# A change to a kernel

A Trainium2 kernel in Tile. Each change is traced through the code before it is run; then its result is given, and at the end why.

## The inputs

From the reference program:

~~~python
D_MODEL = 1024
BATCH = 1
SEQ = 1024
DEPTH = 2
DEC_BATCH = 8
DEC_SEQ = 8
PAST_LEN = 8192
PAGE_SIZE = 128
N_PAIRS = DEPTH // 2
A_WIDTH = D_MODEL // 2
CONV_WIDTH = 3
B_WIDTH = D_MODEL // 2
HEAD_SIZE = 64
B_HEADS = B_WIDTH // HEAD_SIZE
DECAY_LORA = 64
AAA_LORA = 64
C_WIDTH = D_MODEL // 2
POOL_WINDOWS = (2, 4, 8, 16)
POOL_GROUPS = len(POOL_WINDOWS)
POOL_GROUP_DIM = C_WIDTH // POOL_GROUPS
POOL_HIST = max(POOL_WINDOWS) - 1
D_WIDTH = D_MODEL // 2
CHUNK = 128
D_GROUPS = 4
D_GROUP_DIM = D_WIDTH // D_GROUPS
SHIFT_COLS = 3 * B_WIDTH + DECAY_LORA + AAA_LORA
EVEN_COLS = 4 * A_WIDTH + SHIFT_COLS + B_WIDTH
ODD_COLS = 2 * C_WIDTH + 3 * D_WIDTH
RMS_EPS = 1e-6
LN_EPS = 1e-5
GN_EPS = 64e-5
kernel_name = "hybrid_conv_rwkv7_pool_chunkmlp_step"
_drawn_inputs = setup_inputs
def setup_inputs(seed: int = 0) -> dict:
    key = jax.random.key(seed)
    ks = jax.random.split(key, 32)
    nrm = lambda i, shape, s=1.0: s * jax.random.normal(ks[i], shape, jnp.float32)
    return {
        "x_prompt": nrm(0, (BATCH, SEQ, D_MODEL)),
        "x_sample": nrm(1, (DEC_BATCH, DEC_SEQ, D_MODEL)),
        "state_conv": nrm(2, (N_PAIRS, DEC_BATCH, CONV_WIDTH - 1, A_WIDTH)),
        "state_shift": nrm(3, (N_PAIRS, DEC_BATCH, SHIFT_COLS)),
        "state_wkv": nrm(4, (N_PAIRS, DEC_BATCH, B_HEADS, HEAD_SIZE, HEAD_SIZE), 0.3),
        "state_pool": nrm(5, (N_PAIRS, DEC_BATCH, POOL_HIST, C_WIDTH)),
        "norm_w": 1.0 + nrm(6, (DEPTH, D_MODEL), 0.1),
        "final_norm_w": 1.0 + nrm(7, (D_MODEL,), 0.1),
        "w_in_even": nrm(8, (N_PAIRS, D_MODEL, EVEN_COLS), D_MODEL ** -0.5),
        "conv_w": nrm(9, (N_PAIRS, CONV_WIDTH, A_WIDTH), CONV_WIDTH ** -0.5),
        "shift_mu": jax.random.uniform(ks[10], (N_PAIRS, SHIFT_COLS), jnp.float32),
        "w0": 0.5 + nrm(11, (N_PAIRS, B_WIDTH), 0.5),
        "w2": nrm(12, (N_PAIRS, DECAY_LORA, B_WIDTH), 0.5 * DECAY_LORA ** -0.5),
        "a0": nrm(13, (N_PAIRS, B_WIDTH), 0.1),
        "a2": nrm(14, (N_PAIRS, AAA_LORA, B_WIDTH), 0.5 * AAA_LORA ** -0.5),
        "k_k": 0.85 + nrm(15, (N_PAIRS, B_WIDTH), 0.1),
        "k_a": 1.0 + nrm(16, (N_PAIRS, B_WIDTH), 0.1),
        "r_k": nrm(17, (N_PAIRS, B_HEADS, HEAD_SIZE), 0.1),
        "gn_g": 1.0 + nrm(18, (N_PAIRS, B_WIDTH), 0.1),
        "gn_b": nrm(19, (N_PAIRS, B_WIDTH), 0.01),
        "w_out_even": nrm(20, (N_PAIRS, A_WIDTH + B_WIDTH, D_MODEL), (A_WIDTH + B_WIDTH) ** -0.5),
        "w_in_odd": nrm(21, (N_PAIRS, D_MODEL, ODD_COLS), D_MODEL ** -0.5),
        "pool_w": nrm(22, (N_PAIRS, POOL_GROUPS, POOL_GROUP_DIM, POOL_GROUP_DIM), POOL_GROUP_DIM ** -0.5),
        "pool_scale": 1.0 + nrm(23, (N_PAIRS, C_WIDTH), 0.1),
        "v_ln_g": 1.0 + nrm(24, (N_PAIRS, D_WIDTH), 0.1),
        "v_ln_b": nrm(25, (N_PAIRS, D_WIDTH), 0.01),
        "spatial_w": nrm(26, (N_PAIRS, D_GROUPS, CHUNK, CHUNK), CHUNK ** -0.5),
        "spatial_b": 1.0 + nrm(27, (N_PAIRS, D_GROUPS, CHUNK), 0.1),
        "w_out_odd": nrm(28, (N_PAIRS, C_WIDTH + D_WIDTH, D_MODEL), (C_WIDTH + D_WIDTH) ** -0.5),
    }
def setup_inputs(seed=0):
    import zlib
    import numpy as np
    out = dict(_drawn_inputs(seed))
    spreads = {}
    factors = {'gn_b': 8.0, 'v_ln_b': 5.621}
    for name, (base, spread) in spreads.items():
        noise = np.random.default_rng([zlib.crc32(name.encode()), seed]).standard_normal(out[name].shape)
        drawn = base * np.exp(spread * noise) if base else spread * noise
        out[name] = __import__('jax').numpy.asarray(drawn.astype(out[name].dtype))
    for name, factor in factors.items():
        out[name] = (out[name] * factor).astype(out[name].dtype)
    return out
~~~

## The kernel

This version passes the check below. Parts that the changes do not touch are left out, as marked.

~~~python
import numpy as np
import concourse.bass as bass
import concourse.tile as tile
from concourse import mybir
F32 = mybir.dt.float32
F32R = mybir.dt.float32r
AF = mybir.ActivationFunctionType
ALU = mybir.AluOpType
AX = mybir.AxisListType
PSUM = bass.MemoryType.PSUM
# ... lines 11 to 16 stand in the diff
RMS_EPS, LN_EPS, GN_EPS = 1e-6, 1e-5, 64e-5
PV = {}
_o = 0
for _n, _w in (("norm0", 8), ("norm1", 8), ("normf", 8), ("mu", 13), ("k_k", 4), ("k_a", 4), ("r_k", 4),
               ("a0", 4), ("gn_g", 4), ("gn_b", 4), ("cw0", 4), ("cw1", 4), ("cw2", 4),
               ("pscale", 4), ("ln_g", 4), ("ln_b", 4)):
    PV[_n] = (_o, _w)
    _o += _w
PV_W = _o
CS = {}
_o = 0
for _n, _w in (("ident", 128), ("tri", 128), ("tris", 64), ("mG", 128), ("mGs", 128), ("half", 1), ("bd", 2),
               ("bd128", 128), ("bmask", 8), ("tri128", 128), ("icnt", 64)):
# ... lines 30 to 32 left out
def constants():
# ... lines 34 to 49 left out
    put("bd128", (i[:, None] // 64 == i[None] // 64))
# ... lines 51 to 58 left out
def build(nc, tc, a):
    from contextlib import ExitStack
    ctx = ExitStack()
    def pool(name, bufs=1, space=None, es=ctx, **kw):
        if space is not None:
            kw["space"] = space
        return es.enter_context(tc.tile_pool(name=name, bufs=bufs, **kw))
    def mk(p, shape, name, bufs=1, dt=F32):
        return p.tile(list(shape), dt, name=name, tag=name, bufs=bufs)
    V, A, G, PE = nc.vector, nc.scalar, nc.gpsimd, nc.tensor
    mm, tt, stt = PE.matmul, V.tensor_tensor, V.scalar_tensor_tensor
    act = A.activation
    cpool = pool("const")
    wpool = pool("w")
    pd = pool("pd", space=PSUM)
    dr = pool("dr", space=DRAM)
    cst = mk(cpool, [128, CS_W], "cst")
    nc.scalar.dma_start(cst, a["cst"])
    pv = mk(cpool, [128, PV_W], "pv")
    nc.scalar.dma_start(pv, a["pv"])
    def C(name, rows=128):
        o, w = CS[name]
        return cst[:rows, o:o + w]
    def P(name, j):
        o, w = PV[name]
        return pv[:, o + j:o + j + 1]
    ident = C("ident")
    nhalf = mk(cpool, [128, 8], "nhalf")
    G.memset(nhalf, -0.5)
    a0h = mk(cpool, [128, 4], "a0h")
    V.tensor_scalar(a0h, pv[:, PV["a0"][0]:PV["a0"][0] + 4], 0.5, None, ALU.mult)
    kah = mk(cpool, [128, 4], "kah")
    V.tensor_scalar(kah, pv[:, PV["k_a"][0]:PV["k_a"][0] + 4], 0.5, None, ALU.mult)
    kah1 = mk(cpool, [128, 4], "kah1")
    V.tensor_scalar(kah1, pv[:, PV["k_a"][0]:PV["k_a"][0] + 4], -0.5, 1.0, ALU.mult, ALU.add)
    rkbd = mk(cpool, [128, 4, 128], "rkbd")
    kkbd = mk(cpool, [128, 4, 2], "kkbd")
    kk2 = mk(cpool, [128, 4], "kk2")
    o = PV["k_k"][0]
    tt(kk2, pv[:, o:o + 4], pv[:, o:o + 4], ALU.mult)
    for p in range(4):
        V.tensor_scalar(rkbd[:, p, :], C("bd128"), P("r_k", p), None, ALU.mult)
        V.tensor_scalar(kkbd[:, p, :], C("bd"), kk2[:, p:p + 1], None, ALU.mult)
    onesc = mk(cpool, [128, 2], "onesc")
    G.memset(onesc, 1.0)
    urgent = tc.high_priority
    ydr = {}
    x1dr = {}
    def weight(src):
        out = []
# ... lines 109 to 116 stand in the diff
            out.append((hi, lo))
        return out
    def product(ps, w, h, c0, n):
        for k in range(KT):
            wh, wl = w[k // 4]
            hh, hl = h[k]
            mm(ps, wh[:, k % 4, :], hh[:, c0:c0 + n], start=k == 0, stop=False)
            mm(ps, wh[:, k % 4, :], hl[:, c0:c0 + n], start=False, stop=False)
            mm(ps, wl[:, k % 4, :], hh[:, c0:c0 + n], start=False, stop=k == KT - 1)
    def split_to(hi, lo, x):
        A.copy(hi, x)
        tt(lo, x, hi.bitcast(F32), ALU.subtract)
    def token_rstd(acc, n, ms, psp, pname):
        ng = (n + 127) // 128
        ss = mk(psp, [128, 512], pname, 2)
        for g in range(ng):
            t = min(128, n - 128 * g)
            mm(ss[:t, g:g + 1], acc[:, 128 * g:128 * g + t], onesc[:, 0:1], start=True, stop=True)
        for g in range(ng):
            t = min(128, n - 128 * g)
            V.tensor_scalar(ms[:t, g:g + 1], ss[:t, g:g + 1], 1.0 / 1024, RMS_EPS, ALU.mult, ALU.add)
            G.tensor_tensor(ms[:t, g:g + 1], ms[:t, g:g + 1], nhalf[:t, 0:1], ALU.pow)
    def spread_rstd(ms, n, sp, psp, pname, dname="d"):
        ng = (n + 127) // 128
        rx = mk(sp, [128, 384], dname, 1).rearrange("p (g t) -> p g t", g=3)
        rt = mk(psp, [128, 512], pname, 2)
        for g in range(ng):
            t = min(128, n - 128 * g)
            V.tensor_copy(rx[:t, g, :], ms[:t, g:g + 1].broadcast_to([t, 128]))
            PE.transpose(rt[:, 128 * g:128 * g + t], rx[:t, g, :], ident[:t, :t])
        rstd = mk(sp, [128, 384], "rms_r", 1)
        A.copy(rstd[:, :n], rt[:, :n])
        return rstd
    l0, l0r = ExitStack(), ExitStack()
    ring = pool("ring", es=l0r, side="right")
    ev = pool("ev", es=l0r, side="right")
    units = pool("units", es=l0)
    rw = pool("rw", es=l0)
    pc = pool("pc", 4, space=PSUM, es=l0)
    def psum_d(n):
        t = mk(pd, [128, 512], "dn", 2)
        return t[:, :n]
    w2a = mk(cpool, [65, 512], "w2a")
    nc.scalar.dma_start(w2a, a["w2a"])
    a2t = mk(cpool, [128, 512], "a2t")
    nc.scalar.dma_start(a2t[64:128], a["a2"])
    shst = mk(cpool, [128, 13, 9], "shst")
# ... lines 164 to 194 stand in the diff
                sq = mk(ev, [128, 384], "d", 1)
                act(sq[:, :n], x[:, :n], AF.Square)
# ... lines 197 to 211 stand in the diff
            h.append((hi, lo))
        return h
    class Blk:
        pass
    def shift_tile(B, j, h):
        n = B.n
        w = weight(a["win0"][16 + j])
        ps = psum_d(n)
        product(ps, w, h, 0, n)
        q = mk(ev, [128, 385], "q", 2)
        A.copy(q[:, 1:1 + n], ps)
        if B.i == 0:
            G.memset(q[:, 0:1], 0.0)
        else:
            G.tensor_copy(q[:, 0:1], carry[:, j:j + 1])
        d = mk(ev, [128, 384], "d", 1)
        tt(d[:, :n], q[:, 0:n], q[:, 1:1 + n], ALU.subtract)
        if B.i == 0:
            tt(d[:, 0:65:8], shst[:, j, :], q[:, 1:66:8], ALU.subtract)
            G.tensor_copy(shout[:, j, 0:8], q[:, 8:65:8])
        if B.i < 2:
            G.tensor_copy(carry[:, j:j + 1], q[:, n:n + 1])
        else:
            G.tensor_copy(shout[:, j, 8:9], q[:, n:n + 1])
        return q, d
    def shifted(B, j, h, out):
        with urgent():
          q, d = shift_tile(B, j, h)
          stt(out, d[:, :B.n], P("mu", j), q[:, 1:1 + B.n], ALU.mult, ALU.add)
    def in_proj_qkv(B, h):
        n = B.n
        B.S28 = mk(ev, [128, 384], "s28")
        shifted(B, 12, h, B.S28[:, :n])
        B.tw = mk(ev, [65, 384], "tw")
        act(B.tw[0:64, :n], B.S28[0:64, :n], AF.Tanh)
        G.memset(B.tw[64:65, :n], 1.0)
        B.KS = mk(units, [128, 4, 384], "KS")
        B.R = mk(units, [128, 4, 384], "R")
        B.Vt = mk(units, [128, 4, 384], "V")
        for p in range(4):
            shifted(B, 4 + p, h, B.KS[:, p, :n])
        for p in range(4):
            shifted(B, p, h, B.R[:, p, :n])
        for p in range(4):
            shifted(B, 8 + p, h, B.Vt[:, p, :n])
    def in_proj_bz(B, h):
        n = B.n
        B.sz = mk(dr, [128, 4, 384], f"zd{B.i}")
        for p in range(4):
# ... lines 261 to 265 left out
            nc.sync.dma_start(B.sz[:, p, :n], z[:, :n])
    def mixer_a(B, h, js):
# ... lines 268 to 276 left out
        for j in js:
            ps = part(8 + j)
            ac = mk(ev, [128, 384], "ma", 3)
            with urgent():
                A.copy(ac[:, :n], ps)
            ps = part(j)
            up = mk(ev, [128, 386], "up", 1)
            cv = mk(ev, [128, 384], "ma", 3)
            with urgent():
                G.tensor_copy(up[:, 0:2], pcarry[:, j, :])
                tt(up[:, 2:2 + npr], ps[:, s0:], ac[:, s0:n], ALU.mult)
                if smp:
                    us = mk(ev, [128, 8, 10], "us", 1)
                    G.tensor_copy(us[:, :, 0:2], cvst[:, j])
                    v8 = lambda x: x.rearrange("p (b t) -> p b t", b=8)
                    tt(us[:, :, 2:10], v8(ps[:, 0:64]), v8(ac[:, 0:64]), ALU.mult)
                A.mul(cv[:, s0:n], up[:, 2:2 + npr], P("cw2", j))
                stt(cv[:, s0:n], up[:, 1:1 + npr], P("cw1", j), cv[:, s0:n], ALU.mult, ALU.add)
                stt(cv[:, s0:n], up[:, 0:npr], P("cw0", j), cv[:, s0:n], ALU.mult, ALU.add)
                G.tensor_copy(pcarry[:, j, :], up[:, npr:npr + 2])
                if B.i == 2:
                    G.tensor_copy(cvout[:, j, 8, :], up[:, npr:npr + 2])
                if smp:
                    c8 = v8(cv[:, 0:64])
                    A.mul(c8, us[:, :, 2:10], P("cw2", j))
                    stt(c8, us[:, :, 1:9], P("cw1", j), c8, ALU.mult, ALU.add)
                    stt(c8, us[:, :, 0:8], P("cw0", j), c8, ALU.mult, ALU.add)
                    G.tensor_copy(cvout[:, j, 0:8, :], us[:, :, 8:10])
            ps = part(12 + j)
            sz = mk(ev, [128, 384], "ma", 3)
            with urgent():
                act(sz[:, :n], ps, AF.Silu)
                tt(cv[:, :n], cv[:, :n], sz[:, :n], ALU.mult)
            ps = part(4 + j)
            y = mk(ev, [128, 384], "yst", 2)
            with urgent():
                tt(y[:, :n], ps, cv[:, :n], ALU.mult)
# ... lines 314 to 324 stand in the diff
    def pp():
        return mk(pc, [128, 512], "pp", 4)
    def big4(name="iv"):
        return mk(rw, [128, 32, 32], name, 2)
    def v3(x, n=4):
        return x.rearrange("p (a b) -> p a b", a=n)
    def rwkv_begin(B):
# ... lines 332 to 334 left out
        B.ng = (n - s0) // 128
        B.gl = ([(0, 64, None)] if smp else []) + [(s0 + 128 * g, 128, g) for g in range(B.ng)]
        B.i0 = 1 if smp else 0
        B.nch = 2 * B.ng + B.i0
        B.PC = mk(rw, [64, 6, 8], "PC", 2)
        B.GT, B.BK, B.AR, B.XT = {}, {}, {}, {}
        B.bon = mk(dr, [128, 4, 384], f"bn{B.i}")
        B.vd = mk(dr, [384, 512], f"vd{B.i}")
        B.yr = mk(dr, [128, 4, 384], f"yr{B.i}")
        B.dl = mk(dr, [B.nch, 8, 64, 64], f"dl{B.i}")
    def rwkv_prep(B, t0, T, g):
        cols = slice(t0, t0 + T)
        nc_ = 8 if g is None else 2
        ng_ = 1 if g is None else 2
        Lc = T // nc_
        BK = B.BK[g] = mk(units, [128, 4, 2, 2, 64], "BK", 3)
        AR = B.AR[g] = mk(units, [128, 4, 2, 2, 64], "AR", 3)
        sb, sk, sa, sr = (X[:, :, 0:ng_, q, :] for X in (BK, AR) for q in (0, 1))
        def c4(x):
            return x.rearrange("p a (c s) -> p a c s", c=nc_)
        if g is None:
            m4 = lambda x: x[:, :, 0, :].rearrange("p a (c s) -> p a c s", c=8)
        else:
            m4 = lambda x: x
        g4 = lambda x: x.rearrange("p (a c s) -> p a c s", a=4, c=ng_)
        ap = pp()
        for p in range(4):
            mm(ap[:, p * T:(p + 1) * T], a2t[64:128, p * 128:(p + 1) * 128], B.S28[64:128, cols], start=True, stop=True)
# ... lines 363 to 369 stand in the diff
            mm(ssp[:T, 2 * p:2 * p + 2], sq[:, p * T:(p + 1) * T], kkbd[:, p, :], start=True, stop=True)
# ... lines 371 to 381 stand in the diff
            mm(cum[:, p * T:(p + 1) * T], lt[:T, p * 128:(p + 1) * 128], tri, start=True, stop=True)
        Pp = mk(rw, [128, 520], "Pp", 1)[:, :4 * nc_ * (Lc + 1)].rearrange("p (a c s) -> p a c s", a=4, c=nc_)
        G.memset(Pp[:, :, :, 0:1], 1.0)
        c4p = cum[:, :4 * T].rearrange("p (a c s) -> p a c s", a=4, c=nc_)
# ... lines 386 to 399 stand in the diff
        tt(v3(kp), v3(kp), B.KS[:, :, cols], ALU.mult)
        if g is None:
            stt(sb[:, :, 0, :], sb[:, :, 0, :], 1.0, v3(kkn), ALU.add, ALU.mult)
# ... lines 403 to 414 stand in the diff
            for p in range(4):
                for e in range(2):
                    mm(gp[e][:, p * 128:(p + 1) * 128],
                       BK[64 * e:64 * e + 64, p, c, :, :].rearrange("p a s -> p (a s)"),
                       AR[64 * e:64 * e + 64, p, c, :, :].rearrange("p a s -> p (a s)"),
                       start=True, stop=True)
            for e in range(2):
                tt(GT[:, e::2, :], v3(gp[e]), m.unsqueeze(1).broadcast_to([128, 4, 128]), ALU.mult)
# ... lines 423 to 428 stand in the diff
        else:
# ... lines 430 to 435 stand in the diff
            mm(bon[:, p * T:(p + 1) * T], rkbd[:, p, :], kp[:, p * T:(p + 1) * T], start=True, stop=True)
# ... lines 437 to 442 stand in the diff
        vt = tmp()
        A.copy(vt[:T], vps[:T])
        nc.sync.dma_start(B.vd[cols, :], vt[:T])
    def rwkv_inverse(B):
        nch, i0 = B.nch, B.i0
        n8 = nch * 8
        Q = 2 * n8
        Lb = big4()
        for (t0, T, g) in B.gl:
            lo, k = (0, 1) if g is None else (i0 + 2 * g, 2)
            for b in range(2):
                nc.gpsimd.dma_start(Lb[b * n8 + 8 * lo:b * n8 + 8 * (lo + k)],
                                    B.dl[lo:lo + k, :, 32 * b:32 * b + 32, 32 * b:32 * b + 32].rearrange(
                                        "i h s t -> (i h) s t"))
        X = big4()
        G.memset(X[:Q], 0.0)
        G.memset(X[:Q].rearrange("p a b -> p (a b)")[:, 0:1024:33], 1.0)
        prod = mk(rw, [128, 256], "prod")
        for q in range(31):
            k, r = q + 1, 31 - q
            o = X[:Q, 0:k, k:32]
            pr = prod[:Q, 0:k * r].rearrange("p (k r) -> p k r", k=k)
# ... lines 465 to 472 stand in the diff
        nc.gpsimd.dma_start(B.dn.rearrange("i h k t -> (i h) k t"), Xn[:n8])
# ... lines 474 to 495 stand in the diff
            r0 = 64 * c + 32
            A.copy(qs[r0:r0 + 32], v3(qps[r0:r0 + 32, 0:256], 8))
        xps = pp()
        for c in range(2):
            r0 = 64 * c + 32
            for hd in range(8):
                mm(xps[64 * c:64 * c + 32, hd * 32:hd * 32 + 32], qs[r0:r0 + 32, hd, :], XT[r0:r0 + 32, hd, 32:64],
                   start=True, stop=True)
        for c in range(2):
# ... lines 505 to 513 stand in the diff
        t = big4("i4").rearrange("p a b -> p (a b)")
        bkT, UV = v3(t[:, 0:512], 8), v3(t[:, 512:1024], 8)
        vload(B, UV[64:128], 0 if g is None else B.gl[g + B.i0][0] + 64 * c)
        bps = pp()
        for p in range(4):
# ... lines 519 to 534 stand in the diff
        act(sq[:T], yc[:T], AF.Square)
        vs = mk(rw, [128, 8], "gvs", 1)
        V.tensor_reduce(vs[:T], v3(sq[:T], 8), AX.X, ALU.add)
# ... lines 538 to 543 stand in the diff
        y = tmp("iP", 1)[:, :4 * T]
        for p in range(4):
            s = slice(p * T, (p + 1) * T)
            act(y[:, s], ft[:, s], AF.Identity, scale=P("gn_g", p), bias=P("gn_b", p))
        tt(y, y, bz, ALU.add)
        tt(y, y, z, ALU.mult)
        nc.sync.dma_start(B.yr[:, :, t0:t0 + T], v3(y))
    def rwkv_chunk(B, g, c, parts, yps):
        l0_ = B.gl[g + B.i0][0] + 64 * c
        XT, AR, GT = B.XT[g], B.AR[g], B.GT[2 * g + c]
        lo, hi = 64 * c, 64 * c + 64
        bkT, UV = parts
        SV = state["SV"]
        if SV is None:
            SV = mk(rw, [128, 8, 64], "SV", 2)
            G.memset(SV[0:64], 0.0)
        if (g, c) == (0, 0):
            vload(B, SV[64:128], l0_)
        rps = mk(pc, [128, 512], "pch", 1)
        for hd in range(8):
# ... lines 564 to 573 stand in the diff
        for hd in range(8):
            p, e = divmod(hd, 2)
# ... lines 576 to 581 stand in the diff
        tt(SVn[0:64], s3, B.PC[:, 2 * g + c, :].unsqueeze(2).broadcast_to([64, 8, 64]), ALU.mult)
        last = (g, c) == (B.ng - 1, 1)
        if not last:
            vload(B, SVn[64:128], l0_ + 64)
        elif B.i == 2:
            nc.sync.dma_start(a["wkvp"], SVn[0:64])
        state["SV"] = SVn
    def rwkv_sample(B):
# ... lines 590 to 595 stand in the diff
            return v3(t, 8)
# ... lines 597 to 610 stand in the diff
        rq = pp()
        for hd in range(8):
# ... lines 613 to 634 stand in the diff
                hd = 2 * p + e
                ex = tmp()
                tt(v3(ex, 8), UV[:, hd:hd + 1, :].broadcast_to([128, 8, 64]),
                   C("bmask").unsqueeze(2).broadcast_to([128, 8, 64]), ALU.mult)
                mm(sp[64 * e:64 * e + 64], bkT[:, hd, :], ex, start=True, stop=True)
            tt(S0, v3(sp, 8), S0, ALU.add)
            tt(S0, S0, B.PCs[:, p, :].unsqueeze(2).broadcast_to([128, 8, 64]), ALU.mult)
            nc.sync.dma_start(a["wkvs"][2 * p:2 * p + 2].rearrange("e k b v -> (e k) b v"), S0)
    def out_proj0(B):
        n = B.n
        c0 = BLK[B.i][0]
        h = []
        for k in range(KT):
            x = mk(ev, [128, 384], "x", 2)
            nc.sync.dma_start(x[:, :n], ydr[(B.i, k)][:, :n])
            hi = mk(ring, [128, 384], "hi", RB, F32R)
            lo = mk(ring, [128, 384], "lo", RB, F32R)
            split_to(hi[:, :n], lo[:, :n], x[:, :n])
            h.append((hi, lo))
        acc = mk(ev, [128, 384], "acc")
        for t in range(8):
            w = weight(a["wout0"][t])
            ps = psum_d(n)
# ... lines 658 to 670 stand in the diff
        B.ms = mk(cpool, [128, 4], f"ms1_{B.i}")
        token_rstd(acc, n, B.ms, pd, "dn")
    Bs = []
    for i in range(3):
        B = Blk()
# ... lines 676 to 729 stand in the diff
        rwkv_inverse(b2)
    mixer_a(b2, hs[2], range(4))
    out_proj0(b0)
    out_proj0(b1)
    with boost(mark):
        recur(b2)
# ... lines 736 to 742 left out
    for k in range(KT):
        hi = mk(hp, [128, NT], "h1hi", 8, F32R)
        lo = mk(hp, [128, NT], "h1lo", 8, F32R)
        h1.append((hi, lo))
    def norm1(B):
        n, c0 = B.n, B.c0
        r = spread_rstd(B.ms, n, hp, pl, "pl", "rx")
        for k in range(KT):
            x = mk(hp, [128, 384], "xn", 3)
            nc.sync.dma_start(x[:, :n], x1dr[(B.i, k)][:, :n])
            stt(x[:, :n], x[:, :n], P("norm1", k), r[:, :n], ALU.mult, ALU.mult)
            split_to(h1[k][0][:, c0:c0 + n], h1[k][1][:, c0:c0 + n], x[:, :n])
# ... lines 755 to 761 stand in the diff
    nc.scalar.dma_start(plst, a["poolst"])
    pw = mk(e1p, [128, 4, 128], "pw")
    nc.scalar.dma_start(pw, a["pool_w"])
    ws = mk(e1p, [128, 4, 128], "ws")
    nc.scalar.dma_start(ws, a["spT"])
    wss = mk(e1p, [64, 4, 64], "wss")
    G.memset(wss, 0.0)
    for b in range(8):
        nc.scalar.dma_start(wss[8 * b:8 * b + 8, :, 8 * b:8 * b + 8], a["spT"][0:8, :, 0:8])
    tt(ws, ws, C("tri128").unsqueeze(1).broadcast_to([128, 4, 128]), ALU.mult)
    tt(wss, wss, C("tri128")[0:64, 0:64].unsqueeze(1).broadcast_to([64, 4, 64]), ALU.mult)
    cb = mk(e1p, [128, 4, 128], "cb")
    nc.scalar.dma_start(cb, a["spb"].partition_broadcast(128))
    cbs = mk(e1p, [128, 4, 64], "cbs")
    for b in range(8):
        G.tensor_copy(cbs[:, :, 8 * b:8 * b + 8], cb[:, :, 0:8])
    ones = mk(e1p, [128, 128], "ones")
    G.memset(ones, 1.0)
    ps = mk(pl, [128, 512], "pl", None)
    mm(ps, ones, ws.rearrange("p g t -> p (g t)"), start=True, stop=True)
    for g in range(4):
        stt(cb[:, g, :], ps[:, g * 128:(g + 1) * 128], P("ln_b", g), cb[:, g, :], ALU.mult, ALU.add)
    ps = mk(pl, [128, 512], "pl", None)
    mm(ps[:, 0:256], ones[0:64], wss.rearrange("p g t -> p (g t)"), start=True, stop=True)
    for g in range(4):
        stt(cbs[:, g, :], ps[:, g * 64:(g + 1) * 64], P("ln_b", g), cbs[:, g, :], ALU.mult, ALU.add)
    lng = mk(e1p, [64, 512], "lng")
    nc.scalar.dma_start(lng, a["ln_g"].partition_broadcast(64))
    lnb = mk(e1p, [64, 512], "lnb")
    nc.scalar.dma_start(lnb, a["ln_b"].partition_broadcast(64))
    def dense1(src, h, evac, bs=None):
        w = weight(src)
        for B in bs or Bs:
            ps = psum_d(B.n)
            product(ps, w, h, B.c0, B.n)
# ... lines 797 to 800 left out
    for g in range(4):
        v = big()
        dense1(a["win1"][12 + g], h1, lambda B, ps: A.copy(v[:, B.c0:B.c0 + B.n], ps))
        vt.append(v)
    MX = [big() for g in range(4)]
    for ti in range(9):
        T, c0 = (64, 0) if ti == 0 else (128, 64 + 128 * (ti - 1))
        ps = mk(pl, [128, 512], "pl", None)
        for g in range(4):
            PE.transpose(ps[:T, g * 128:(g + 1) * 128], vt[g][:, c0:c0 + T], ident)
# ... lines 811 to 831 left out
    for g in range(4):
# ... lines 833 to 865 left out
        yc = big()
        y1.append(yc)
        for B in Bs:
# ... lines 869 to 885 left out
    for k in range(KT):
        hi = mk(hp, [128, NT], "h1hi", 8, F32R)
        lo = mk(hp, [128, NT], "h1lo", 8, F32R)
# ... lines 889 to 892 left out
    def evo(t, B, ps):
        x = mk(e1p, [128, 384], "x1s", 2)
        nc.sync.dma_start(x[:, :B.n], x1dr[(B.i, t)][:, :B.n])
        xx = x2[t][:, B.c0:B.c0 + B.n]
        tt(xx, ps, x[:, :B.n], ALU.add)
        acc = accs[B.i]
        if t == 0:
            act(acc[:, :B.n], xx, AF.Square)
        else:
            sq = mk(e1p, [128, 384], "sq1", 2)
            act(sq[:, :B.n], xx, AF.Square)
            tt(acc[:, :B.n], acc[:, :B.n], sq[:, :B.n], ALU.add)
    def final(B):
        ms = mk(e1p, [128, 4], "rms_m", 2)
        token_rstd(accs[B.i], B.n, ms, pl, "pl")
        r = spread_rstd(ms, B.n, hp, pl, "pl", "rx")
        s = slice(B.c0, B.c0 + B.n)
        for k in range(KT):
            y = mk(hp, [128, 384], "xn", 3)
            stt(y[:, :B.n], x2[k][:, s], P("normf", k), r[:, :B.n], ALU.mult, ALU.mult)
            nc.sync.dma_start(a["yT"][k, :, s], y[:, :B.n])
    for bs in ((b1, b2), (b0,)):
        for t in range(8):
            dense1(a["wout1"][t], yhl, lambda B, ps: evo(t, B, ps), bs)
        for B in bs:
# ... lines 918 to 924 left out
def layout(i):
    f = lambda n: np.ascontiguousarray(np.asarray(i[n]))
    cat = np.concatenate
    ar = {}
    x = cat([f("x_sample").reshape(64, 1024), f("x_prompt").reshape(1024, 1024)], 0)
    ar["xT"] = x.T.reshape(8, 128, NT)
# ... lines 931 to 933 left out
    ar["win0"] = wt(f("w_in_even")[0])
    ar["wout0"] = wt(f("w_out_even")[0])
    ar["win1"] = wt(f("w_in_odd")[0])
    ar["wout1"] = wt(f("w_out_odd")[0])
    col = lambda v: v.reshape(-1, 128).T
    nw = f("norm_w")
    cw = f("conv_w")[0]
    ar["pv"] = cat([col(nw[0]), col(nw[1]), col(f("final_norm_w")), col(f("shift_mu")[0]), col(f("k_k")[0]),
                    col(f("k_a")[0]), col(f("r_k")[0].reshape(-1)), col(f("a0")[0]), col(f("gn_g")[0]),
                    col(f("gn_b")[0]), col(cw[0]), col(cw[1]), col(cw[2]), col(f("pool_scale")[0]),
                    col(f("v_ln_g")[0]), col(f("v_ln_b")[0])], 1)
# ... lines 945 to 951 stand in the diff
    ar["wkv"] = f("state_wkv")[0].transpose(1, 3, 0, 2)
    ar["poolst"] = f("state_pool")[0].reshape(8, 15, 4, 128).transpose(3, 2, 0, 1)
    ar["pool_w"] = f("pool_w")[0].transpose(1, 0, 2)
    ar["spT"] = f("spatial_w")[0].transpose(2, 0, 1)
    ar["spb"] = f("spatial_b")[0]
    ar["ln_g"] = f("v_ln_g")[0]
    ar["ln_b"] = f("v_ln_b")[0]
    return {k: np.ascontiguousarray(v) for k, v in ar.items()}
def results(r):
    y = r["yT"].reshape(1024, NT).T
    yp = y[64:].reshape(1, 1024, 1024)
    ys = y[:64].reshape(8, 8, 1024)
# ... lines 964 to 970 left out
    return (c(yp), c(ys), c(cv[8:].reshape(1, 1, 2, 512)), c(cv[:8].reshape(1, 8, 2, 512)),
# ... lines 972 to 974 left out
def kernel(**inputs):
    import concourse.bacc as bacc
    from concourse.bass_utils import run_bass_kernel_spmd as run
# ... lines 978 to 986 left out
~~~

## The check

Each version is built for the chip and then run in the instruction-level simulator with its race detector on. The run must end, and the outputs must be finite and agree with the reference within bounds. A version can fail by a data race, a semaphore race, a deadlock, NaN or inf, wrong values, a read of memory that it has not written, or a refusal by the build. The simulator fills memory that was never written with NaN and refuses most reads of bytes that still belong to an earlier tile. Tile gives a tile its slot at its first write; tiles of one tag take their slots in the order in which the code first writes them, while other ready work may be reordered; a deadlock over slots is found when the kernel is built. The race detector takes semaphore waits and drains, with what follows from them, as order. Queue order serves between TensorE's matmuls and transposes, except in the row-tile case below; on another engine it does not order a compute instruction's write after an earlier compute instruction's read, whatever the distance. It also counts as data races, when nothing orders them, two engines on one PSUM bank and 32-partition quadrant, reads included; two matmuls from different row tiles of one tiling mode into one bank and quadrant; and two Pool instructions in which different Q7 cores both read or both write the same 16 partitions, the cores being counted from each operand's start partition. A wait on an engine's compute instruction covers its earlier compute instructions. Most reads of SBUF or PSUM bytes last written under another tensor's name are refused, padding included.

## Change 1, to the kernel above

~~~diff
--- before.py
+++ after.py
@@ -11,6 +11,7 @@
 DRAM = bass.MemoryType.DRAM
 KT = 8
 RB = 12
+WB = 4
 NT = 1088
 BLK = ((0, 320), (320, 384), (704, 384))
 KAPPA = float(np.exp(-0.5))
@@ -109,8 +110,8 @@
         for q in range(2):
             raw = mk(wpool, [128, 4, 128], "wraw", 4)
             nc.sync.dma_start(raw, src[:, 4 * q:4 * q + 4, :])
-            hi = mk(wpool, [128, 4, 128], "whi", 3, F32R)
-            lo = mk(wpool, [128, 4, 128], "wlo", 3, F32R)
+            hi = mk(wpool, [128, 4, 128], "whi", WB, F32R)
+            lo = mk(wpool, [128, 4, 128], "wlo", WB, F32R)
             with tc.high_priority():
                 A.copy(hi, raw)
                 tt(lo, raw, hi.bitcast(F32), ALU.subtract)
@@ -164,31 +165,30 @@
     nc.scalar.dma_start(shst, a["shift"])
     cvst = mk(cpool, [128, 4, 8, 2], "cvst")
     nc.scalar.dma_start(cvst, a["conv"])
-    kkrow = mk(cpool, [128, 512], "kkrow")
-    nc.scalar.dma_start(kkrow, a["k_k"].partition_broadcast(128))
-    V.tensor_scalar(kkrow, kkrow, -1.0, None, ALU.mult)
+    kkn_ = mk(cpool, [128, 4], "kkn_")
+    V.tensor_scalar(kkn_, pv[:, PV["k_k"][0]:PV["k_k"][0] + 4], -1.0, None, ALU.mult)
     carry = mk(cpool, [128, 13], "carry")
     shout = mk(cpool, [128, 13, 9], "shout")
     cvout = mk(cpool, [128, 4, 9, 2], "cvout")
     pcarry = mk(cpool, [128, 4, 2], "pcarry")
     G.memset(pcarry, 0.0)
-    def rms_h(bi, src):
-        c0, n = BLK[bi]
+    def rms_stat(B):
+        n, c0 = B.n, B.c0
         acc = mk(ev, [128, 384], "acc")
-        xs = []
-        if bi == 0:
+        B.xs = []
+        if B.i == 0:
             for q in range(3):
                 t = mk(rw, [128, 8, 128], "GT", 6).rearrange("p a b -> p (a b)")
                 for k in range(3 * q, min(3 * q + 3, KT)):
                     x = t[:, n * (k % 3):n * (k % 3) + n]
-                    nc.sync.dma_start(x, src(k))
-                    xs.append(x)
+                    nc.sync.dma_start(x, a["xT"][k, :, c0:c0 + n])
+                    B.xs.append(x)
         for k in range(KT):
-            if bi == 0:
-                x = xs[k]
+            if B.i == 0:
+                x = B.xs[k]
             else:
                 x = mk(ev, [128, 384], "x", 2)
-                nc.sync.dma_start(x[:, :n], src(k))
+                nc.sync.dma_start(x[:, :n], a["xT"][k, :, c0:c0 + n])
             if k == 0:
                 act(acc[:, :n], x[:, :n], AF.Square)
             else:
@@ -197,15 +197,17 @@
                 tt(acc[:, :n], acc[:, :n], sq[:, :n], ALU.add)
         ms = mk(ev, [128, 4], "rms_m", 2)
         token_rstd(acc, n, ms, pd, "dn")
-        rstd = spread_rstd(ms, n, ev, pd, "dn")
+        B.rstd = spread_rstd(ms, n, ev, pd, "dn")
+    def rms_h(B):
+        n, c0 = B.n, B.c0
         h = []
         for k in range(KT):
-            if bi == 0:
-                x = xs[k]
+            if B.i == 0:
+                x = B.xs[k]
             else:
                 x = mk(ev, [128, 384], "x", 2)
-                nc.sync.dma_start(x[:, :n], src(k))
-            stt(x[:, :n], x[:, :n], P("norm0", k), rstd[:, :n], ALU.mult, ALU.mult)
+                nc.sync.dma_start(x[:, :n], a["xT"][k, :, c0:c0 + n])
+            stt(x[:, :n], x[:, :n], P("norm0", k), B.rstd[:, :n], ALU.mult, ALU.mult)
             hi = mk(ring, [128, 384], "hi", RB, F32R)
             lo = mk(ring, [128, 384], "lo", RB, F32R)
             split_to(hi[:, :n], lo[:, :n], x[:, :n])
@@ -314,11 +316,7 @@
             yd = mk(dr, [128, 384], f"yd{B.i}_{j}")
             nc.sync.dma_start(yd[:, :n], y[:, :n])
             ydr[(B.i, j)] = yd
-    XTs = []
-    for q in range(3):
-        t = mk(rw, [128, 8, 64], f"xt{q}")
-        G.memset(t, 0.0)
-        XTs.append(t)
+    XTs = [mk(rw, [128, 8, 64], f"xt{q}") for q in range(3)]
     state = {"SV": None}
     def tmp(name="tm", bufs=3):
         return mk(rw, [128, 512], name, bufs)
@@ -363,7 +361,7 @@
         for p in range(4):
             act(sb[:, p], ap[:, p * T:(p + 1) * T].rearrange("p (c s) -> p c s", c=ng_), AF.Tanh,
                 bias=a0h[:, p:p + 1], scale=0.5)
-        sq = tmp("sqk", 1)[:, :4 * T]
+        sq = tmp("kkn", 1)[:, :4 * T]
         act(v3(sq), B.KS[:, :, cols], AF.Square)
         ssp = pp()
         for p in range(4):
@@ -371,11 +369,13 @@
         rna = mk(rw, [128, 8], "rn", 2)
         V.tensor_scalar(rna[:T], ssp[:T, 0:8], 1e-24, None, ALU.max)
         G.tensor_tensor(rna[:T], rna[:T], nhalf[:T], ALU.pow)
+        yield
         lw = pp()
         mm(lw[:T], B.tw[0:65, cols], w2a, start=True, stop=True)
         lt = tmp()
         act(lt[:T], lw[:T], AF.Tanh, scale=0.5)
         V.tensor_scalar(lt[:T], lt[:T], 1.0, None, ALU.add)
+        yield
         cum = pp()
         tri = C("tri") if g is not None else C("tris", 64)
         for p in range(4):
@@ -386,14 +386,17 @@
         act(Pp[:, :, :, 1:], c4p, AF.Exp, scale=-0.5 * KAPPA)
         iP = tmp("iP", 1)[:, :4 * T].rearrange("p (a c s) -> p a c s", a=4, c=nc_)
         act(iP, c4p, AF.Exp, scale=0.5 * KAPPA)
+        yield
         x = tmp()
-        tt(v3(x[:T], 8), rna[:T].unsqueeze(2).broadcast_to([T, 8, 64]), v3(kkrow[:T], 8), ALU.mult)
+        A.copy(v3(x[:T], 8), rna[:T].unsqueeze(2).broadcast_to([T, 8, 64]))
         rT = pp()
         for p in range(4):
             PE.transpose(rT[:, p * T:(p + 1) * T], x[:T, p * 128:(p + 1) * 128], ident[:T, :T])
         kkn = tmp("kkn", 1)[:, :4 * T]
-        tt(v3(kkn), B.KS[:, :, cols], v3(rT[:, :4 * T]), ALU.mult)
+        for p in range(4):
+            stt(v3(kkn)[:, p, :], rT[:, p * T:(p + 1) * T], kkn_[:, p:p + 1], B.KS[:, p, cols], ALU.mult, ALU.mult)
         kv4 = kkn.rearrange("p (a c s) -> p a c s", a=4, c=nc_)
+        yield
         kp = tmp()[:, :4 * T]
         for p in range(4):
             act(g4(kp)[:, p], sb[:, p], AF.Identity, scale=kah[:, p:p + 1], bias=kah1[:, p:p + 1])
@@ -403,12 +406,15 @@
         else:
             sb2 = sb.rearrange("p a c s -> p (a c) s")
             stt(sb2, sb2, 1.0, kkn.rearrange("p (a s) -> p a s", s=64), ALU.add, ALU.mult)
+        yield
         tt(m4(sb), m4(sb), iP, ALU.mult)
         tt(m4(sa), kv4, Pp[:, :, :, 0:Lc], ALU.mult)
+        yield
         tt(m4(sk), kp.rearrange("p (a c s) -> p a c s", a=4, c=nc_), iP, ALU.mult)
         tt(m4(sr), c4(B.R[:, :, cols]), Pp[:, :, :, 1:], ALU.mult)
         m = C("mGs") if g is None else C("mG")
         for c in range(ng_):
+            yield
             ci = 4 if g is None else 2 * g + c
             gp = [pp(), pp()]
             GT = mk(rw, [128, 8, 128], "GT", 6)
@@ -423,6 +429,7 @@
             B.GT[ci] = GT
             i = 0 if g is None else B.i0 + ci
             nc.gpsimd.dma_start(B.dl[i].rearrange("h s t -> s h t"), GT[0:64, :, 0:64])
+        yield
         if g is None:
             B.PCs = mk(rw, [128, 4, 8], "PCs")
             V.tensor_copy(B.PCs, Pp[:, :, :, Lc])
@@ -430,6 +437,7 @@
             pco = B.PC[:, 2 * g:2 * g + 2]
             for e in range(2):
                 V.tensor_copy(pco[:, :, e::2].rearrange("k c p -> k p c"), Pp[64 * e:64 * e + 64, :, :, Lc])
+        yield
         tt(v3(kp), v3(kp), B.R[:, :, cols], ALU.mult)
         bon = pp()
         for p in range(4):
@@ -437,6 +445,7 @@
         bv = tmp()[:, :4 * T]
         tt(v3(bv), B.Vt[:, :, cols], v3(bon[:, :4 * T]), ALU.mult)
         nc.sync.dma_start(B.bon[:, :, cols], v3(bv))
+        yield
         vps = pp()
         for p in range(4):
             PE.transpose(vps[:T, p * 128:(p + 1) * 128], B.Vt[:, p, cols], ident)
@@ -465,8 +474,9 @@
             tt(pr, X[:Q, 0:k, q:q + 1].broadcast_to([Q, k, r]),
                Lb[:Q, q:q + 1, k:32].broadcast_to([Q, k, r]), ALU.mult)
             tt(o, o, pr, ALU.add)
-        B.dx = mk(dr, [2, nch, 8, 32, 32], f"dx{B.i}")
-        nc.gpsimd.dma_start(B.dx.rearrange("b i h k t -> (b i h) k t"), X[:Q])
+        for b in range(2):
+            nc.gpsimd.dma_start(B.dl[:, :, 32 * b:32 * b + 32, 32 * b:32 * b + 32].rearrange("i h k t -> (i h) k t"),
+                                X[b * n8:(b + 1) * n8])
         Xn = big4()
         V.tensor_copy(Xn[:n8], X[:n8].rearrange("p k i -> p i k"))
         B.dn = mk(dr, [nch, 8, 32, 32], f"dn{B.i}")
@@ -474,22 +484,19 @@
     def rwkv_merge(B, g):
         if g is None:
             t = B.XT[None] = XTs[2]
-            for b in range(2):
-                nc.sync.dma_start(t[32 * b:32 * b + 32, :, 32 * b:32 * b + 32], B.dx[b, 0].rearrange("h k t -> k h t"))
+            nc.sync.dma_start(t[0:64], B.dl[0].rearrange("h k t -> k h t"))
             return
         XT = B.XT[g] = XTs[g]
-        X11 = mk(rw, [32, 2, 8, 32], "x11", 1)
+        X11 = a2t[0:32, :].rearrange("u (i s) -> u i s", s=32)
+        i = 2 * g + B.i0
+        nc.gpsimd.dma_start(X11, B.dn[i:i + 2].rearrange("i h u s -> u (i h) s"))
         for c in range(2):
-            i = 2 * g + c + B.i0
-            for b in range(2):
-                r0 = 64 * c + 32 * b
-                nc.sync.dma_start(XT[r0:r0 + 32, :, 32 * b:32 * b + 32], B.dx[b, i].rearrange("h k t -> k h t"))
-            nc.sync.dma_start(X11[:, c], B.dn[i].rearrange("h u s -> u h s"))
+            nc.sync.dma_start(XT[64 * c:64 * c + 64], B.dl[i + c].rearrange("h k t -> k h t"))
         qps = pp()
         for c in range(2):
             r0 = 64 * c + 32
             for hd in range(8):
-                mm(qps[r0:r0 + 32, hd * 32:hd * 32 + 32], B.GT[2 * g + c][0:32, hd, 32:64], X11[:, c, hd, :],
+                mm(qps[r0:r0 + 32, hd * 32:hd * 32 + 32], B.GT[2 * g + c][0:32, hd, 32:64], X11[:, 8 * c + hd, :],
                    start=True, stop=True)
         qs = mk(rw, [128, 8, 32], "qs", 1)
         for c in range(2):
@@ -505,9 +512,9 @@
             A.copy(XT[64 * c:64 * c + 32, :, 32:64], v3(xps[64 * c:64 * c + 32, 0:256], 8))
         for c in range(2):
             for e in range(2):
-                nc.sync.dma_start(B.GT[2 * g + c][0:64, e::2, 0:64], B.AR[g][64 * e:64 * e + 64, :, c, 0, :])
-        nc.sync.dma_start(B.AR[g][0:64, :, :, 0, :].rearrange("k p c s -> k (p c) s"),
-                          B.AR[g][64:128, :, :, 1, :].rearrange("k p c s -> k (p c) s"))
+                A.copy(B.GT[2 * g + c][0:64, e::2, 0:64], B.AR[g][64 * e:64 * e + 64, :, c, 0, :])
+        A.copy(B.AR[g][0:64, :, :, 0, :].rearrange("k p c s -> k (p c) s"),
+               B.AR[g][64:128, :, :, 1, :].rearrange("k p c s -> k (p c) s"))
     def vload(B, dst, l0_):
         nc.sync.dma_start(dst, B.vd[l0_:l0_ + 64, :].rearrange("s (h v) -> s h v", h=8))
     def chunk_parts(B, g, c):
@@ -519,16 +526,12 @@
             PE.transpose(bps[:, p * 128:(p + 1) * 128], B.BK[g][:, p, c, :, :].rearrange("p a s -> p (a s)"), ident)
         A.mul(bkT, v3(bps, 8), C("half"))
         return bkT, UV
-    def group_norm(B, yp, t0, T):
-        bz = tmp()[:, :4 * T]
-        nc.sync.dma_start(v3(bz), B.bon[:, :, t0:t0 + T])
-        z = tmp()[:, :4 * T]
-        nc.sync.dma_start(v3(z), B.sz[:, :, t0:t0 + T])
+    def group_norm(yp, T):
         y3 = v3(yp[:T], 8)
         sm = mk(rw, [128, 8], "gsm", 1)
         V.tensor_reduce(sm[:T], y3, AX.X, ALU.add)
         V.tensor_scalar(sm[:T], sm[:T], 1.0 / 64, None, ALU.mult)
-        yc = tmp("kkn", 1)
+        yc = tmp("yc", 1)
         yc3 = v3(yc[:T], 8)
         tt(yc3, y3, sm[:T].unsqueeze(2).broadcast_to([T, 8, 64]), ALU.subtract)
         sq = tmp("iP", 1)
@@ -538,6 +541,12 @@
         V.tensor_scalar(vs[:T], vs[:T], 1.0 / 64, GN_EPS, ALU.mult, ALU.add)
         G.tensor_tensor(vs[:T], vs[:T], nhalf[:T], ALU.pow)
         tt(yc3, yc3, vs[:T].unsqueeze(2).broadcast_to([T, 8, 64]), ALU.mult)
+        return yc
+    def group_out(B, yc, t0, T):
+        bz = tmp()[:, :4 * T]
+        nc.sync.dma_start(v3(bz), B.bon[:, :, t0:t0 + T])
+        z = tmp()[:, :4 * T]
+        nc.sync.dma_start(v3(z), B.sz[:, :, t0:t0 + T])
         ft = pp()
         for p in range(4):
             PE.transpose(ft[:, p * T:(p + 1) * T], yc[:T, p * 128:(p + 1) * 128], ident[:T, :T])
@@ -564,10 +573,12 @@
             mm(rps[lo:hi, hd * 64:hd * 64 + 64], GT[:, hd, 0:64], SV[:, hd, :], start=True, stop=True)
         RH = mk(rw, [128, 8, 64], "RH", 1)
         A.copy(RH[lo:hi], v3(rps[lo:hi], 8))
+        yield
         ups = mk(pc, [128, 512], "pch", 1)
         for hd in range(8):
             mm(ups[0:64, hd * 64:hd * 64 + 64], XT[lo:hi, hd, :], RH[lo:hi, hd, :], start=True, stop=True)
         A.copy(UV[0:64], v3(ups[0:64], 8))
+        yield
         sps = mk(pc, [128, 512], "pch", 1)
         for hd in range(8):
             mm(sps[0:64, hd * 64:hd * 64 + 64], bkT[:, hd, :], UV[:, hd, :], start=True, stop=True)
@@ -576,6 +587,7 @@
             o = yps[lo:hi, hd * 64:hd * 64 + 64]
             mm(o, AR[0:64, p, c, 1 - e, :], SV[0:64, hd, :], start=True, stop=False)
             mm(o, GT[:, hd, 64:128], UV[:, hd, :], start=False, stop=True)
+        yield
         s3 = v3(sps[0:64], 8)
         tt(s3, s3, SV[0:64], ALU.add)
         SVn = mk(rw, [128, 8, 64], "SV", 2)
@@ -590,6 +602,7 @@
         GT, AR, XT = B.GT[4], B.AR[None], B.XT[None]
         bkT, UV = chunk_parts(B, None, 0)
         G.memset(UV[0:64], 0.0)
+        yield
         def s0(p):
             t = tmp()
             nc.sync.dma_start(t, a["wkv"][2 * p:2 * p + 2].rearrange("e k b v -> (e k) (b v)"))
@@ -597,14 +610,16 @@
         ra = [pp(), pp()]
         ra = [x.rearrange("v (p q t) -> v p q t", p=4, q=2) for x in ra]
         for p in range(4):
+            yield
             S0 = s0(p)
             for e in range(2):
                 h64 = slice(64 * e, 64 * e + 64)
                 for b in range(8):
                     mm(ra[e][0:64, p, :, 8 * b:8 * b + 8], S0[h64, b, :], AR[h64, p, 0, :, 8 * b:8 * b + 8],
                        start=True, stop=True)
+        yield
         r1 = v3(tmp(), 8)
-        ys = v3(tmp()[:, 0:256])
+        ys = v3(mk(rw, [128, 256], "ys", 1))
         for e in range(2):
             A.copy(r1[0:64, e::2, :], ra[e][0:64, :, 0, :])
             A.copy(ys[64 * e:64 * e + 64], ra[e][0:64, :, 1, :])
@@ -613,22 +628,28 @@
             o = rq[0:64, hd * 64:hd * 64 + 64]
             mm(o, r1[0:64, hd, :], ident[0:64, 0:64], start=True, stop=False)
             mm(o, GT[:, hd, 0:64], UV[:, hd, :], start=False, stop=True)
+        yield
         r2 = v3(tmp(), 8)
         A.copy(r2[0:64], v3(rq[0:64], 8))
         up = pp()
         for hd in range(8):
             mm(up[0:64, hd * 64:hd * 64 + 64], XT[0:64, hd, :], r2[0:64, hd, :], start=True, stop=True)
         A.copy(UV[0:64], v3(up[0:64], 8))
+        yield
         yps = pp()
         for hd in range(8):
             p, e = divmod(hd, 2)
             mm(yps[64 * e:64 * e + 64, p * 64:p * 64 + 64], UV[:, hd, :], GT[:, hd, 64:128], start=True, stop=True)
         tt(ys, v3(yps[:, 0:256]), ys, ALU.add)
+        yield
         yt = pp()
         for p in range(4):
             PE.transpose(yt[0:64, p * 128:(p + 1) * 128], ys[:, p, :], ident)
-        group_norm(B, yt, 0, 64)
-        for p in range(4):
+        yc = group_norm(yt, 64)
+        yield
+        group_out(B, yc, 0, 64)
+        for p in range(4):
+            yield
             S0 = s0(p)
             sp = pp()
             for e in range(2):
@@ -658,13 +679,14 @@
             product(ps, w, h, 0, n)
             x = mk(ev, [128, 384], "x", 2)
             nc.sync.dma_start(x[:, :n], a["xT"][t, :, c0:c0 + n])
-            tt(x[:, :n], ps, x[:, :n], ALU.add)
-            if t == 0:
-                act(acc[:, :n], x[:, :n], AF.Square)
-            else:
-                sq = mk(ev, [128, 384], "d", 1)
-                act(sq[:, :n], x[:, :n], AF.Square)
-                tt(acc[:, :n], acc[:, :n], sq[:, :n], ALU.add)
+            with urgent():
+                tt(x[:, :n], ps, x[:, :n], ALU.add)
+                if t == 0:
+                    act(acc[:, :n], x[:, :n], AF.Square)
+                else:
+                    sq = mk(ev, [128, 384], "d", 1)
+                    act(sq[:, :n], x[:, :n], AF.Square)
+                    tt(acc[:, :n], acc[:, :n], sq[:, :n], ALU.add)
             xd = mk(dr, [128, 384], f"xd{B.i}_{t}")
             nc.sync.dma_start(xd[:, :n], x[:, :n])
             x1dr[(B.i, t)] = xd
@@ -676,54 +698,69 @@
         B.i, (B.c0, B.n) = i, BLK[i]
         Bs.append(B)
     hs = []
-    def start(B):
-        hs.append(rms_h(B.i, lambda k: a["xT"][k, :, B.c0:B.c0 + B.n]))
     def rwkv_in(B):
         in_proj_qkv(B, hs[B.i])
         in_proj_bz(B, hs[B.i])
     def recur(B, nxt=None):
-        todo = []
+        done = [0]
+        for t0, T, g in B.gl:
+            rwkv_merge(B, g)
+        def chain():
+            parts, last = chunk_parts(B, 0, 0), None
+            for g in range(B.ng):
+                yps = mk(pc, [128, 512], "py", 1)
+                for c in range(2):
+                    nx = None
+                    if (g, c) != (B.ng - 1, 1):
+                        nx = chunk_parts(B, g + c, 1 - c)
+                    yield from rwkv_chunk(B, g, c, parts, yps)
+                    yield
+                    if last is not None:
+                        group_out(B, *last)
+                        last = None
+                    parts = nx
+                last = group_norm(yps, 128), B.gl[g + B.i0][0], 128
+                done[0] += 1
+                yield
+            group_out(B, *last)
+        def prep():
+            for q, x in enumerate(nxt.gl):
+                while done[0] < min(q + 1, B.ng):
+                    yield
+                yield from rwkv_prep(nxt, *x)
+                yield
+        streams = [chain()]
+        if B.i == 0:
+            streams.append(rwkv_sample(B))
         if nxt is not None:
             rwkv_begin(nxt)
-            todo = list(nxt.gl)
-        for t0, T, g in B.gl:
-            rwkv_merge(B, g)
-        if B.i == 0:
-            rwkv_sample(B)
-        parts = chunk_parts(B, 0, 0)
-        for g in range(B.ng):
-            yps = mk(pc, [128, 512], "py", 1)
-            for c in range(2):
-                nx = None
-                if (g, c) != (B.ng - 1, 1):
-                    nx = chunk_parts(B, g + c, 1 - c)
-                rwkv_chunk(B, g, c, parts, yps)
-                parts = nx
-            group_norm(B, yps, B.gl[g + B.i0][0], 128)
-            if todo:
-                rwkv_prep(nxt, *todo.pop(0))
-        for x in todo:
-            rwkv_prep(nxt, *x)
+            streams.append(prep())
+        while streams:
+            streams = [x for x in streams if next(x, 0) is None]
         for p in range(4):
             ydr[(B.i, 4 + p)] = B.yr[:, p, :]
     def boost(mark):
         return tc.high_priority(tc.cur_priority - mark)
     b0, b1, b2 = Bs
-    start(b0)
+    rms_stat(b0)
+    hs.append(rms_h(b0))
     rwkv_in(b0)
     rwkv_begin(b0)
     for x in b0.gl:
-        rwkv_prep(b0, *x)
+        for _ in rwkv_prep(b0, *x):
+            pass
     rwkv_inverse(b0)
     mark = tc.cur_priority
+    rms_stat(b1)
     mixer_a(b0, hs[0], range(4))
-    start(b1)
+    hs.append(rms_h(b1))
     rwkv_in(b1)
     with boost(mark):
         recur(b0, b1)
         rwkv_inverse(b1)
+    rms_stat(b2)
     mixer_a(b1, hs[1], range(4))
-    start(b2)
+    hs.append(rms_h(b2))
     rwkv_in(b2)
     with boost(mark):
         recur(b1, b2)
@@ -755,7 +792,8 @@
     out_proj0(b2)
     norm1(b0)
     norm1(b1)
-    norm1(b2)
+    with urgent():
+        norm1(b2)
     l0r.close()
     e1p = pool("e1p", es=l1, side="right", reuse_waits="tile")
     plst = mk(e1p, [128, 4, 8, 15], "plst")
@@ -945,7 +983,6 @@
     ar["cst"] = constants()
     ar["w2a"] = cat([f("w2")[0], f("w0")[0][None]], 0)
     ar["a2"] = f("a2")[0]
-    ar["k_k"] = f("k_k")[0]
     sh = f("state_shift")[0].reshape(8, 13, 128).transpose(2, 1, 0)
     ar["shift"] = cat([sh, np.zeros((128, 13, 1), np.float32)], 2)
     ar["conv"] = f("state_conv")[0].reshape(8, 2, 4, 128).transpose(3, 2, 0, 1)
~~~

### Trace

**Step 1. The hunks in order.**
- `WB = 4`: tags `whi`/`wlo` go from 3 to 4 slots.
- `kkrow` and its DMA go; `kkn_` [128,4] = -k_k from `pv`.
- `rms_h` splits into `rms_stat(B)` and `rms_h(B)`, with `B.xs` and `B.rstd` carried.
- `XTs` loses its zero memsets.
- `rwkv_prep`: `sq` moves from tag `sqk` to `kkn`; ten `yield` lines (one inside the `for c` loop); `kkn` is now formed by `stt`.
- `rwkv_inverse`: X goes back into the diagonal blocks of `B.dl`; `B.dx` goes.
- `rwkv_merge`: whole 64x64 blocks come from `B.dl`; `X11` is a view of `a2t[0:32]`; three DMAs become ScalarE copies.
- `group_norm` splits into `group_norm(yp, T)`, which returns `yc` (tag `yc`, 1 slot), and `group_out`.
- `rwkv_chunk` and `rwkv_sample` become generators; `ys` gets its own tag.
- `out_proj0`: urgent block. `recur`: round robin of `chain`, `rwkv_sample`, `prep`. The driver moves `rms_stat` earlier; `norm1(b2)` is urgent; `ar["k_k"]` goes.

**Step 2. Space.** `whi`/`wlo` +4096 B, `yc` +2048, `ys` +1024, `kkn_` small; `kkrow`, `sqk`, `x11` -6144. The growth is about 1 KiB. The total cannot be formed from the printed lines.

**Step 3. Is XT complete without memset?** `nc.sync.dma_start(XT[64 * c:64 * c + 64], B.dl[i + c]...)` writes all 64 rows, 8 heads, 64 columns. The off-diagonal blocks hold GT after the mask. The elimination in `rwkv_inverse` uses `Lb[:Q, q:q+1, k:32]`, with columns above the row, so L is strictly upper and a causal mask leaves rows 32:64, columns 0:32 at zero. The upper right block is overwritten by `A.copy(XT[64 * c:64 * c + 32, :, 32:64], ...)`. In the sample case 8-token blocks do not cross 32. The mask lines are left out; nothing printed contradicts this.

**Step 4. Indices.** For b0 `nch = 5`, `n8 = 40`, so X[0:40] and X[40:80] go to blocks b = 0 and 1, the mirror of the Lb load. `i = 2g + i0` is 1 for g = 0; `dn[1:3]` gives 16 planes of 32, and `a2t[0:32]` viewed as [32,16,32] takes them. `X11[:, 8 * c + hd, :]` picks plane (c, hd), starting at partition 0 like `GT[0:32]`. The parameter rows of `a2t` are 64:128, disjoint. The sizes agree.

**Step 5. ScalarE copies in merge.** Both GT copies read AR half 0 before `A.copy(B.AR[g][0:64, ..., 0, :], B.AR[g][64:128, ..., 1, :])` overwrites it; the shapes are [64,4,64] and [64,8,64]. The tile dependencies record the write after read and the earlier read of GT by `dl`. All operands are in SBUF and ScalarE may write them.

**Step 6. kkn algebra.** Formerly KS * transpose(rna * -k_k); now rT * `kkn_[:, p]` * KS, with k_k per partition of pair p. It is equal. `stt` has one PSUM tensor input (rT) and one SBUF tensor input (KS), which is legal. `sq` under `kkn` is read by `ssp` before the later `kkn` write, which needs `rT`, hence `rna`, hence `ssp`. That order is forward.

**Step 7. Generators.** Each `yield` gives None, so `next(x, 0) is None` keeps the stream; exhaustion gives 0 and drops it. The b0 prep is drained by `for _ in`. Nothing is skipped.

**Step 8. Rounds of `recur(b0, b1)`.** Order in each round: chain, sample, prep.
Chain: rounds 1-4 chunk (0,0) (three yields inside, one after); 5-8 chunk (0,1); round 9 `last = group_norm(yps, 128), ...`; 10-13 chunk (1,0); round 14 starts with `group_out(B, *last)`; 18 group_norm; 19 group_out.
Sample: yield 1 after the memset, yields 2-5 at the four p, yield 6 after the loop, 7 after `rq`, 8 after `up`, 9 after `ys`; round 10 runs `yt` and `yc = group_norm(yt, 64)`; round 11 runs `group_out(B, yc, 0, 64)`; 12-15 the S0 updates.
Prep starts in round 9, when `done[0]` is 1: `iP` in round 11, `kp` in 13, last use of `iP` in 15.

**Step 9. Does `iP` (1 slot) close a cycle?** Prep's `iP` is written in round 11 and last read in 15; the chain's `y` in round 14 wants the slot. Its release needs `sb * iP` and `kp * iP`. `kp` took its `tm` slot in round 13, before `bz` and `z` of round 14, and neither product needs a `pp` tile. The slot comes free; no cycle here.

**Step 10. Does `yc` (1 slot) close a cycle?** The chain's `yc` is written in round 9, and its last reader is `PE.transpose(ft[...], yc[...])` in `group_out` of round 14. The sample's `yc` is to be written in round 10, by `tt(yc3, y3, ...)`. With one slot it must wait for the round 14 transposes.
Those transposes first write `ft = pp()`, a tile of tag `pp`. In code order an earlier `pp` tile is the sample's own `ft` of round 11. Its first write is the transpose of the sample's `yc`. Tiles of one tag are first written in code order, so the chain's `ft` cannot take a slot before the sample's `ft`.
The cycle is: sample `yc` waits for the release of chain `yc`; that waits for chain `ft`; that stands behind sample `ft` in tag `pp`; that needs sample `yc`. Four `pp` slots do not help, since the order blocks, not the count. Meanwhile sample `yt` also keeps a `pp` slot, because its readers sit in the blocked group_norm.

**Step 11. Is the count robust?** The cycle needs sample group_norm and group_out both between chain's rounds 9 and 14. They are at 10 and 11, with a margin of three rounds before 14. In round 9 the chain's group_norm precedes anything of sample's round 10. `boost(mark)` changes priority only, so it does not reorder the two tiles within a tag. In the old code `group_norm` consumed `yc` in its own body, so no other user came in between.

**Step 12. Remaining places.** `B.rstd` (tag `rms_r`, 1 slot) for b1 is written before `mixer_a(b0)` and read in `rms_h(b1)`; mixer_a's printed lines do not use `rms_r`. b1's `acc` is free before `out_proj0`. `B.xs` keeps three GT slots only for b0, released before b0's prep needs more than it has. The `urgent` blocks change priority only.

**Step 13. Weighing.** The `yc`/`pp` cycle follows from program order alone and holds on every schedule, and it is met when the kernel is built. No race, uninitialised read or wrong value was found ahead of it. The residual doubt is whether the first-write order of `pp` is as strict as stated. The forecast is a deadlock found at build.

Verdict before the run: it deadlocks (chance of passing: 12 in 100).

### Result

The version deadlocked.

~~~text
DeadlockException: Deadlock detected!
Tile Pp_3659 (needed by I-3660, InstMemset from kernel.py::384) is waiting for a slot of tag 'Pp' (without tag= or offset=, a tile's tag is its name) of pool 'rw' (bufs=1); all of that tag's slots are held by Pp_3381.
Tile tw_4740 (needed by I-4742, InstMemset from kernel.py::249) is waiting for a slot of tag 'tw' (without tag= or offset=, a tile's tag is its name) of pool 'ev' (bufs=1); all of that tag's slots are held by tw_2223.
Tile yc_3335 (needed by I-3336, InstTensorTensor from kernel.py::536) is waiting for a slot of tag 'yc' (without tag= or offset=, a tile's tag is its name) of pool 'rw' (bufs=1); all of that tag's slots are held by yc_3267.
Tile tm_3411 (needed by I-3412, InstDMACopy from kernel.py::608) is waiting for a slot of tag 'tm' (without tag= or offset=, a tile's tag is its name) of pool 'rw' (bufs=3); all of that tag's slots are held by tm_3346, tm_3359, tm_3361.
Tile gsm_3580 (needed by I-3581, InstTensorReduce from kernel.py::532) is waiting for a slot of tag 'gsm' (without tag= or offset=, a tile's tag is its name) of pool 'rw' (bufs=1); all of that tag's slots are held by gsm_3332.
Tile up_6658 (needed by I-6660, InstTensorCopy from kernel.py::288) is waiting for a slot of tag 'up' (without tag= or offset=, a tile's tag is its name) of pool 'ev' (bufs=1); all of that tag's slots are held by up_6492.
Tile s28_4695 (needed by I-4739, InstTensorScalarPtr from kernel.py::242) is waiting for a slot of tag 's28' (without tag= or offset=, a tile's tag is its name) of pool 'ev' (bufs=1); all of that tag's slots are held by s28_2178.
Tile q_4827 (needed by I-4829, InstTensorCopy from kernel.py::228) is waiting for a slot of tag 'q' (without tag= or offset=, a tile's tag is its name) of pool 'ev' (bufs=2); all of that tag's slots are held by q_4733, q_4783.
[cut]
~~~

## Trying a fix

Step 10 found this fault. yc_3335 is the sample's tile of round 10; yc_3267 is the chain's of round 9, which holds the one slot until round 14. The tm_3411, gsm_3580 and Pp_3659 waits stand behind it. The message is cut.

~~~diff
--- before.py
+++ after.py
@@ -527,10 +527,10 @@
         A.mul(bkT, v3(bps, 8), C("half"))
         return bkT, UV
-    def group_norm(yp, T):
+    def group_norm(yp, T, name="yc"):
         y3 = v3(yp[:T], 8)
         sm = mk(rw, [128, 8], "gsm", 1)
         V.tensor_reduce(sm[:T], y3, AX.X, ALU.add)
         V.tensor_scalar(sm[:T], sm[:T], 1.0 / 64, None, ALU.mult)
-        yc = tmp("yc", 1)
+        yc = tmp(name, 1)
         yc3 = v3(yc[:T], 8)
         tt(yc3, y3, sm[:T].unsqueeze(2).broadcast_to([T, 8, 64]), ALU.subtract)
@@ -646,5 +646,5 @@
         for p in range(4):
             PE.transpose(yt[0:64, p * 128:(p + 1) * 128], ys[:, p, :], ident)
-        yc = group_norm(yt, 64)
+        yc = group_norm(yt, 64, "kkn")
         yield
         group_out(B, yc, 0, 64)
~~~

The sample's result moves to tag kkn. Prep writes and finishes sq there in round 9, the sample uses it in rounds 10 and 11, and prep's kkn follows in round 12, so no lifetimes cross. The chain keeps yc alone. No bytes are added. The chain's iP write of round 14 still waits for prep's round 15, which needs no new slot. Hidden risks are the unknown space total, a later deadlock or race in the unreached rest, and the left-out masks. Chance of passing: 70 in 100.

The patched version passed the check.

The run confirms that moving the sample's result out of `yc` removes the deadlock, and that the space and the masks hold for the check; the patched version was not run on a chip. The patch cures the fault. It adds two waits: the sample's norm waits for prep's `sq`, and prep's `kkn` of round 12 waits for the sample's transposes. All of change 1 stays, except that the sample's result goes back to the tag `kkn`, where `group_norm` wrote it before. The check asks for no further change.

## Why change 1 failed

Tiles of one tag are first written in code order; that rule comes from the statement of the check. It puts the chain's `ft` of round 14 behind the sample's `ft` of round 11, whatever the number of `pp` slots. The link through `pp` is read from the code and the rule; the printed part of the message shows the wait for the slot.

Before the change `group_norm` wrote the tile and read it last in one body with no `yield`, so no other stream could ask for the slot in between. In the patched version the sample's tile still stays open across a `yield`, but in `kkn`, which prep uses in round 9 and not again before round 12, so no stream asks for that slot in between.

On a chip. The build stops while the instructions are being ordered, so no program exists and nothing reaches a chip.

The trace in hindsight. The forecast before the change was run was right. Step 10 decided it, on the rounds counted in step 8, and a recount of the chain, sample and prep rounds agrees. Step 1 has one false count: "three DMAs become ScalarE copies". The diff replaces two DMA statements, into `B.GT` and `B.AR`, which make five transfers per merge of a prompt group. Nothing rests on that number. Step 5 speaks of "Both GT copies", but the loops over `c` and `e` run that copy four times; all four stand before the copy that overwrites `B.AR`, so the order it names holds. The result agrees with the strict first-write order that step 13 doubted, though no wait on `pp` stands in the printed part of the message. Step 3 rested on left-out mask lines, and step 12 on the partly left-out `mixer_a`. The patched version keeps step 9's single `iP` slot and passes, so that suspicion was closed correctly.

To carry over. When a helper is split so that a tile stays open across a `yield`, list every stream that asks for a slot of its tag in the rounds between write and last read. Where they ask for more slots than the tag has, check whether that last read needs, directly or through other tiles, something that must come after the write that waits for the slot. The order of first writes within another tag can make such a link even when that tag has free slots.
